# A change to a kernel

A Trainium2 kernel in raw Bass. Each change is traced through the code before it is run; then its result is given, and at the end why.

## The inputs

From the reference program:

~~~python
D_MODEL = 1024
BATCH = 1
SEQ = 512
DEPTH = 1
GRID_W = 64
CTX_LEN = 256
EPS = 1e-6
NA_HEADS = 8
HEAD_DIM = 64
NA_WIDTH = NA_HEADS * HEAD_DIM
NA_ROWS = 8
NA_COLS = 16
ROPE_THETA = 10000.0
SSD_HEADS = 8
SSD_HEAD_DIM = 64
SSD_WIDTH = SSD_HEADS * SSD_HEAD_DIM
SSD_GROUPS = 2
SSD_STATE = 128
SSD_CONV = 3
SSD_CHUNK = 128
GN = SSD_GROUPS * SSD_STATE
XBC_WIDTH = SSD_WIDTH + 2 * GN
MIX_WIDTH = NA_WIDTH + SSD_WIDTH
IN_WIDTH = 3 * NA_WIDTH + SSD_WIDTH + XBC_WIDTH + 2 * SSD_HEADS
D_FF = 2816
FFN_CONV = 3
DEPTH_2 = 2
N_META = 16
ATT_BLOCK = 128
ATT_HEADS = 16
ATT_HEAD_DIM = 64
DN_HEADS = 8
DN_HEAD_DIM = 128
DN_CONV = 4
DN_CHUNK = 64
FFN_DIM = 2816
N_ATTN_LAYERS = (DEPTH_2 + 1) // 2
N_DN_LAYERS = DEPTH_2 // 2
ATT_HD = ATT_HEADS * ATT_HEAD_DIM
DN_HD = DN_HEADS * DN_HEAD_DIM
ATT_IN = 4 * ATT_HD + ATT_HEADS
DN_IN = 4 * DN_HD + 2 * DN_HEADS
NEG = -1e30
_drawn_inputs = setup_inputs
def setup_inputs(seed=0):
    out = dict(first_inputs(seed))
    for name, value in second_inputs(seed + 1).items():
        if name != "x":
            out[name + "_2"] = value
    return out
def setup_inputs(seed=0):
    import zlib
    import numpy as np
    out = dict(_drawn_inputs(seed))
    spreads = {}
    factors = {'rpb': 3.511, 'ssd_conv_b': 7.49, 'ssd_d': 4.266, 'ffn_conv_b': 8.0}
    for name, (base, spread) in spreads.items():
        noise = np.random.default_rng([zlib.crc32(name.encode()), seed]).standard_normal(out[name].shape)
        drawn = base * np.exp(spread * noise) if base else spread * noise
        out[name] = __import__('jax').numpy.asarray(drawn.astype(out[name].dtype))
    for name, factor in factors.items():
        out[name] = (out[name] * factor).astype(out[name].dtype)
    return out
~~~

## The kernel

This version passes the check below. Parts that the changes do not touch are left out, as marked.

~~~python
from collections import deque, namedtuple
from contextlib import ExitStack
import numpy as np
import concourse.bass as bass
from concourse import mybir
F = mybir.dt.float32
R = mybir.dt.float32r
ALU = mybir.AluOpType
ACT = mybir.ActivationFunctionType
AX = mybir.AxisListType
D = 1024
KD = D // 128
S = 512
# ... lines 14 to 61 left out
    def at(self, sem, *event):
        return self.value[(sem, *event)]
    def up(self, sem, *event):
        self.sent[sem] += 1
        assert self.value[(sem, *event)] >= self.sent[sem], (sem, event)
        return self.handles[sem]
# ... lines 68 to 70 left out
    def up(self):
        self.n += 1
        return self.sem
# ... lines 74 to 76 left out
    def wait_ge(self, sem, value):
        if self.met.get(sem.name, 0) < value:
            self.eng.wait_ge(sem, value)
            self.met[sem.name] = value
# ... lines 81 to 89 left out
def program(nc, io):
    ctx = ExitStack()
    with ctx:
        handles = {n: ctx.enter_context(nc.semaphore(n)) for n in SEMS}
        sig = Signals(handles)
        at, up = sig.at, sig.up
# ... lines 96 to 100 left out
        ps = [ctx.enter_context(nc.psum_tensor(f"ps{i}", [128, 512], F)) for i in range(8)]
        MUL, ADD, SUB = ALU.mult, ALU.add, ALU.subtract
# ... lines 103 to 110 left out
        def put(kind, *ix, banks=0, of=4):
            plan.append((kind, *ix))
            if banks:
                banks_at[(kind, *ix)] = [next_bank(rings[of]) for _ in range(banks)]
            for name in SIGNALS.get(kind, "").split():
                sem, _, tag = name.partition("/")
                sig.mark(sem, kind, *ix, *([tag] if tag else []))
# ... lines 118 to 235 left out
        state = {"load": 0, "raw": 0, "cut": 0}
# ... lines 237 to 243 left out
        def cut_to(j, use):
            while state["cut"] <= j and state["raw"] < len(stream):
                kind, i = stream[state["raw"]]
# ... lines 247 to 259 left out
        def flush(before=1 << 30, now=1 << 30, spare=0):
# ... lines 261 to 512 left out
        ready_at = {}
        def sync_load(sp, w):
            def load(r):
                kind, i = stream[r]
# ... lines 517 to 535 left out
        def scalar_cut(ac, w):
            def cut(j):
# ... lines 538 to 541 left out
                elif slot_of[j] > 3:
                    w.wait_ge(s.lo_pool, at("lo_pool", "gated", 7))
# ... lines 544 to 546 left out
        def low_cut(eng, w, name):
            def cut(j):
# ... lines 549 to 552 left out
                eng.tensor_tensor(wl[slot_of[j]][:, 0:kc, :], raw[r % NRAW][:, 0:kc, :],
                                  wh[slot_of[j]][:, 0:kc, :].bitcast(F), SUB).then_inc(up(name, "cut", j), 1)
# ... lines 555 to 584 left out
        s1 = ExitStack()
# ... lines 586 to 696 left out
        def front_tensor(pe, w, held, free):
            def turn_x(i):
# ... lines 699 to 701 left out
                for h, b in enumerate(bank("turn_x", i)):
# ... lines 703 to 706 left out
                    ins.then_inc(up("turned", "turn_x", i, str(h)), 1)
# ... lines 708 to 735 left out
        def front_scalar(ac, w):
            def turn_x(i):
# ... lines 738 to 744 left out
                for h, b in enumerate(bank("turn_x", i)):
                    w.wait_ge(s.turned, at("turned", "turn_x", i, str(h)))
                    view = ps[b][:, 0:4 * n].rearrange("p (j n) -> p j n", j=4)
                    ac.activation(dst[:, 4 * h:4 * h + 4, t0:t0 + n], view,
                                  ACT.Copy).then_inc(up("copied", "turn_x", i, str(h)), 1)
# ... lines 750 to 768 left out
        def front_vector(dv, w, st):
# ... lines 770 to 795 left out
            def low1(c, x):
# ... lines 797 to 799 left out
                dv.scalar_tensor_tensor(out=hl[:, c, a:a + n], in0=sqb[i][:, 0:n], scalar=mod[:, c, g:g + 1],
                                        in1=hh[:, c, a:a + n].bitcast(F), op0=ADD,
                                        op1=SUB).then_inc(up("lo_dve", "low1", c, x), 1)
# ... lines 803 to 820 left out
        def front_gpsimd(po, w, st):
            def mod_(n):
# ... lines 823 to 830 left out
                po.tensor_tensor(x[:, 0:4, :], x[:, 0:4, :], x[:, 4:8, :], ADD).then_inc(st.up(), 1)
                w.wait_ge(st.sem, st.n)
                po.tensor_tensor(x[:, 0:2, :], x[:, 0:2, :], x[:, 2:4, :], ADD).then_inc(st.up(), 1)
# ... lines 834 to 858 left out
        otm = vflat[:, 0:2048].rearrange("p (m n) -> p m n", m=4)
# ... lines 860 to 940 left out
        def first_tensor(pe, w, held, free):
# ... lines 942 to 979 left out
            def na_turn(u):
                for e, b in enumerate(bank("na_turn", u)):
                    held(b)
                    w.wait_ge(s.exped, at("exped", "na_scores", u, str(e)))
# ... lines 984 to 986 left out
                    ins.then_inc(up("turned", "na_turn", u, str(e)), 1)
# ... lines 988 to 1006 left out
        def softplus_exp(ac, w, a, b, *of):
            w.wait_ge(s.sp_in, at("sp_in", *of, "0"))
            ac.activation(b, a, ACT.Exp).then_inc(up("sp_out", *of, "0"), 1)
# ... lines 1010 to 1016 left out
        def softplus_one(dv, w, a, b, exped, *of):
            w.wait_ge(s.sp_out, at("sp_out", *exped, "0"))
# ... lines 1019 to 1036 left out
        def first_scalar(ac, w):
# ... lines 1038 to 1087 left out
            def na_scores(u):
                for e in range(2):
                    i = 2 * u + e
                    x = sco[i % NSC]
                    w.wait_ge(s.maxed, at("maxed", "na_scores", u, str(e)))
                    ac.activation(x[:, :], x[:, :], ACT.Exp, bias=mx[:, i % 8:i % 8 + 1],
                                  accum_out=rs[:, i % 8:i % 8 + 1]).then_inc(up("exped", "na_scores", u, str(e)), 1)
            def na_turn(u):
                for e, b in enumerate(bank("na_turn", u)):
                    w.wait_ge(s.turned, at("turned", "na_turn", u, str(e)))
                    if u:
                        w.wait_ge(s.weighed, at("weighed", "na_values", u - 1))
                    ac.activation(pts[e], ps[b][:, :], ACT.Copy).then_inc(up("copied", "na_turn", u, str(e)), 1)
            def na_values(u):
# ... lines 1102 to 1104 left out
                ac.activation(otm[:, m, 128 * j:128 * j + 128], ps[b][:, 128:256],
# ... lines 1106 to 1110 left out
        def first_vector(dv, w, st):
# ... lines 1112 to 1140 left out
            def zero_pads():
                w.wait_ge(s.lo_dve, at("lo_dve", "low1", KD - 1, "c"))
# ... lines 1143 to 1154 left out
            def na_scores(u):
                w.wait_ge(s.scored, at("scored", "na_scores", u))
                w.wait_ge(s.biased, at("biased", "na_scores", u))
                for e, b in enumerate(bank("na_scores", u)):
                    i = 2 * u + e
                    x = sco[i % NSC]
                    if i >= NSC:
                        w.wait_ge(s.turned, at("turned", "na_turn", (i - NSC) // 2, str((i - NSC) % 2)))
# ... lines 1163 to 1166 left out
                    dv.tensor_reduce(mx[:, i % 8:i % 8 + 1], x[:, :], AX.X, ALU.max,
                                     negate=True).then_inc(up("maxed", "na_scores", u, str(e)), 1)
            def na_turn(u):
                w.wait_ge(s.exped, at("exped", "na_scores", u, "1"))
                dv.reciprocal(rs[:, 2 * u % 8:2 * u % 8 + 2], rs[:, 2 * u % 8:2 * u % 8 + 2]).then_inc(up("scaled", "na_turn", u), 1)
            def na_values(u):
                m, j = divmod(u, 4)
                b, = bank("na_values", u)
                o = otm[:, m, 128 * j:128 * j + 128]
                w.wait_ge(s.copied, at("copied", "na_values", u))
                dv.tensor_tensor(o, o, ps[b][:, 0:128], MUL).then_inc(up("scaled", "na_values", u), 1)
            return {"rope": rope, "dt_turn": dt_turn, "softplus": softplus_, "zero_pads": zero_pads, "conv": conv,
                    "na_scores": na_scores, "na_turn": na_turn, "na_values": na_values}
        def first_gpsimd(po, w, st):
            def na_scores(u):
# ... lines 1182 to 1185 left out
                for e in range(2):
                    if u >= 2:
                        w.wait_ge(s.maxed, at("maxed", "na_scores", u - 2, str(e)))
                    ins = po.tensor_tensor(bias[:, 2 * (u % 2) + e, :], rel[:, e, x0:x0 + 256], mask[:, j, :], ADD)
                ins.then_inc(up("biased", "na_scores", u), 1)
            return {"na_scores": na_scores}
        mh = ml = None
        sa.close()
        sa = ExitStack()
        mh = sbt(sa, "mh", [128, KD, S], R)
        ml = sbt(sa, "ml", [128, KD, S], R)
# ... lines 1197 to 1201 left out
        x1 = [qT[:, 2 * i:2 * i + 2, :] for i in range(2)]
# ... lines 1203 to 1209 left out
        Cs = [sbt(sb_, f"Cs{i}", [128, 512]) for i in range(4)]
# ... lines 1211 to 1213 left out
        s1.close()
# ... lines 1215 to 1221 left out
        fhl = sbt(sa, "fhl", [128, KD, S], R)
        fh = sbt(sa, "fh", [128, 8, S], R)
        fl = sbt(sa, "fl", [128, 8, S], R)
        gp = [sbt(sa, f"gp{i}", [128, S + 2]) for i in range(2)]
        gy = [sbt(sa, f"gy{i}", [128, S]) for i in range(2)]
# ... lines 1227 to 1236 stand in the diff
            "gp_zero": "pool_x", "fconv": "conved act_fn", "glu": "hi_set lo_dve",
        })
        def put_prep(u):
# ... lines 1240 to 1245 stand in the diff
            for k in ks:
# ... lines 1247 to 1258 stand in the diff
                            lambda m: [("scaled", "yout", 7, "b")], lambda m: "sq_dve",
                            [("biased", "na_scores", 15)])
        NORM_SSD = root_of(S, rstd[:, 0:S], ("sq_dve", "square", SQ_SSD, 3), 1.0 / 512, rstd[:, 0:S])
        for m in range(4):
            put_square(SQ_SSD, m)
        wo_j = first_of("wo")
# ... lines 1265 to 1272 left out
        def put_mixs_low(m):
            put("mixs_low", m)
            sig.mark("lo_pool" if m % 2 else "lo_dve", "mixs_low", m)
        for m in range(4):
            put("mixs", m)
            if m:
                put_mixs_low(m - 1)
# ... lines 1280 to 1286 stand in the diff
                          lambda m: "sq_dve" if m == KD - 1 else "sq_pool", [("normed", "mixs", 3)])
        NORM_1 = root_of(S, rstd[:, 0:S], ("sq_dve", "square", SQ_1, KD - 1), 1.0 / D, rstd[:, 0:S])
        down_j = first_of("down1", 2)
        SQ_2 = square_sum(S, rstd[:, 0:S], lambda m: xl[m], lambda m: [("took_d", "take", down_j + m)],
                          lambda m: "sq_dve" if m == KD - 1 else "sq_pool", [("normed", "norm2", KD - 1)])
# ... lines 1292 to 1297 left out
        gemm(("wo",), lambda j, m: put_square(SQ_1, m), tail=True, done=2)
# ... lines 1299 to 1305 left out
        put("gp_zero")
        def feed_up1(c):
            if c is not None and c < KD:
                put("norm2", c)
                take_sqb(("lo_dve", "low2", c), "norm2", c)
# ... lines 1311 to 1323 left out
        def by_rows(x):
            return x.rearrange("p (r w) -> p r w", w=64)
        def by_columns(x):
            return x.rearrange("p (w r) -> p r w", r=8)
# ... lines 1328 to 1333 left out
        def scan_tensor(pe, w, held, free):
            def rates1():
                b, b2 = bank("rates1")
# ... lines 1337 to 1339 left out
                w.wait_ge(s.scaled, at("scaled", "steps1"))
                pe.matmul(v[:, :, 0:8], C("upper"), dA[:, :, 0:8], start=True, stop=True)
                pe.matmul(v[:, :, 8:16], C("lower"), dA[:, :, 8:16], start=True,
                          stop=True).then_inc(up("multiplied", "rates1", "cum"), 1)
                pe.matmul(ps[b2][:, 0:96].rearrange("p (c h) -> p c h", h=16), C("ones"), dA[:, :, :], start=True,
                          stop=True).then_inc(up("multiplied", "rates1", "tot"), 1)
                free[b] = [(s.scaled, at("scaled", "rates1", "pos"))]
                free[b2] = [(s.exped, at("exped", "rates1", "cd"))]
            def turn_s(c):
                b, b2 = bank("turn_s", c)
# ... lines 1350 to 1353 left out
                ins.then_inc(up("turned", "turn_s", c, "0"), 1)
# ... lines 1355 to 1358 left out
                ins.then_inc(up("turned", "turn_s", c, "1"), 1)
                free[b] = [(s.copied, at("copied", "turn_s", c, "0"))]
                free[b2] = [(s.copied, at("copied", "turn_s", c, "1"))]
            def state_(k):
                d, c, _ = STATES[k]
                b, = bank("state", k)
                held(b)
                name = "pool_x" if d else "scaled"
                w.wait_ge(handles[name], at(name, "state", k))
                w.wait_ge(s.copied, at("copied", "turn_s", c, "1"))
# ... lines 1369 to 1371 left out
                ins.then_inc(up("multiplied", "state", k), 1)
                free[b] = [(s.h_run, at("h_run", "run", k))]
            def prep(u):
                c, g = divmod(u, 2)
                b, *bs = bank("prep", u)
                held(b)
                w.wait_ge(s.act_fn, at("act_fn", "silu_x", 1))
                pe.matmul(ps[b][:, 0:128], xbc[:, 4 + g, TOK[c]:TOK[c] + 128], xbc[:, 6 + g, TOK[c]:TOK[c] + 128],
                          start=True, stop=True).then_inc(up("multiplied", "prep", u, "cb"), 1)
                free[b] = [(s.scaled, at("scaled", "prep", u, "cb"))]
                for d, b in enumerate(bs):
                    held(b)
                    for e in range(4):
                        hd = 8 * d + 4 * g + e
# ... lines 1386 to 1398 stand in the diff
                    o = ps[b][64 * (e % 2):64 * (e % 2) + 64, 128 * (e // 2):128 * (e // 2) + 128]
                    hd = 4 * g + e
                    for d in range(2):
                        x = 2 * (u % 2) + d
                        pe.matmul(o, x1[c % 2][:, d, 64 * hd:64 * hd + 64], Ms[x][:, 128 * e:128 * e + 128],
                                  start=d == 0, stop=False)
                        ins = pe.matmul(o, Hst[:, d, c, 64 * hd:64 * hd + 64], Cs[x][:, 128 * e:128 * e + 128],
                                        start=False, stop=d == 1)
                ins.then_inc(up("weighed", "yout", u), 1)
                free[b] = [(s.scaled, at("scaled", "yout", u, "a1"))]
            return {"rates1": rates1, "turn_s": turn_s, "state": state_, "prep": prep, "yout": yout}
        def scan_scalar(ac, w):
            def mix(m):
                w.wait_ge(s.scaled, at("scaled", "na_values", 4 * m + 3))
                w.wait_ge(s.mm_done, at("mm_done", end_of("z") - 1))
                ac.activation(by_rows(mh[:, m, 0:S]), by_columns(otm[:, m, :]),
                              ACT.Copy).then_inc(up("hi_set", "mix", m), 1)
            def steps1():
                w.wait_ge(s.vec_in, 16)
                ac.activation(small[:, 16:32], col("a_log", 0, 16), ACT.Exp).then_inc(up("act_fn", "steps1"), 1)
            def rates1():
                v = ps[bank("rates1")[1]][:, 0:96].rearrange("p (c h) -> p c h", h=16)
                w.wait_ge(s.scaled, at("scaled", "rates1", "raw"))
                ac.activation(cdec[:, :, :], v, ACT.Exp).then_inc(up("exped", "rates1", "cd"), 1)
                ac.activation(wend[:, :, :], wend[:, :, :], ACT.Exp).then_inc(up("exped", "rates1", "we"), 1)
            def turn_s(c):
                b, b2 = bank("turn_s", c)
                w.wait_ge(s.turned, at("turned", "turn_s", c, "0"))
# ... lines 1427 to 1433 stand in the diff
                    for e in range(4):
# ... lines 1435 to 1446 stand in the diff
            def norm2(c):
                i, _ = sqb_at["norm2", c]
                w.wait_ge(s.normed, at("normed", "norm2", c))
                ac.activation(fhh[:, c, :], sqb[i][:, 0:S], ACT.Identity, bias=mod[:, SH2 + c, 0:1],
                              scale=1.0).then_inc(up("hi_set", "norm2", c), 1)
            def take_up1(j):
# ... lines 1453 to 1457 left out
                w.wait_ge(s.pool_x, at("pool_x", "gp_zero"))
# ... lines 1459 to 1463 left out
                ac.activation(gy[f % 2][:, :], gy[f % 2][:, :], ACT.Silu).then_inc(up("act_fn", "fconv", f), 1)
            def glu(f):
                g = next(i for i, (g0, gn) in enumerate(GROUPS) if f < g0 + gn)
                j = first_of("up1", g) + 2 * (f - GROUPS[g][0]) + 1
                w.wait_ge(s.took_d, at("took_d", "take", j))
# ... lines 1469 to 1481 stand in the diff
                dv.scalar_tensor_tensor(out=dA[:, :, :], in0=dts[:, :, :], scalar=-1.0,
                                        in1=small[:, 16:32].unsqueeze(1).broadcast_to([128, 6, 16]), op0=MUL,
                                        op1=MUL).then_inc(up("scaled", "steps1"), 1)
            def rates1():
                v = [ps[b][:, 0:96].rearrange("p (c h) -> p c h", h=16) for b in bank("rates1")]
                w.wait_ge(s.multiplied, at("multiplied", "rates1", "cum"))
                dv.tensor_scalar(ncum[:, :, :], v[0], -1.0, None, MUL).then_inc(up("scaled", "rates1", "neg"), 1)
                dv.tensor_copy(cumc[:, :, :], v[0]).then_inc(up("scaled", "rates1", "pos"), 1)
                w.wait_ge(s.multiplied, at("multiplied", "rates1", "tot"))
                w.wait_ge(s.scaled, at("scaled", "rates1", "neg"))
                dv.tensor_tensor(wend[:, :, :], v[1], ncum[:, :, :], ADD).then_inc(up("scaled", "rates1", "raw"), 1)
                w.wait_ge(s.exped, at("exped", "rates1", "we"))
                dv.tensor_tensor(wend[:, :, :], wend[:, :, :], dts[:, :, :],
                                 MUL).then_inc(up("scaled", "rates1", "we"), 1)
            def state_(k):
# ... lines 1497 to 1499 left out
                w.wait_ge(s.copied, at("copied", "turn_s", c, "0"))
                w.wait_ge(s.scaled, at("scaled", "rates1", "we"))
                if k >= 4:
                    w.wait_ge(s.multiplied, at("multiplied", "state", k - 4))
                dv.tensor_tensor(heads(xw[k % 4][:, :]), heads(xtm[:, c, :]), over(wend[:, c, 0:8], 64),
                                 MUL).then_inc(up("scaled", "state", k), 1)
            def run(k):
                d, c, first = STATES[k]
                b, = bank("state", k)
                if first:
                    w.wait_ge(s.multiplied, at("multiplied", "state", k))
                    dv.tensor_copy(Hrun[:, d, :], ps[b][:, :]).then_inc(up("h_run", "run", k), 1)
# ... lines 1512 to 1515 left out
                w.wait_ge(s.h_run, at("h_run", "run", k - 2))
                w.wait_ge(s.exped, at("exped", "rates1", "cd"))
                dv.tensor_tensor(heads(now), heads(was), over(cdec[:, c, 8 * d:8 * d + 8], 64), MUL).then_inc(st.up(), 1)
                w.wait_ge(st.sem, st.n)
                w.wait_ge(s.multiplied, at("multiplied", "state", k))
                dv.tensor_tensor(now, now, ps[b][:, :], ADD).then_inc(up("h_run", "run", k), 1)
            def prep(u):
                c, g = divmod(u, 2)
# ... lines 1524 to 1530 stand in the diff
                for d, b in enumerate(bs):
# ... lines 1532 to 1553 stand in the diff
                w.wait_ge(s.weighed, at("weighed", "yout", u))
                w.wait_ge(s.act_fn, at("act_fn", "silu_z"))
                if u:
                    w.wait_ge(s.scaled, at("scaled", "yout", u - 1, "b"))
                for j in range(2):
                    m = 2 * g + j
                    dv.scalar_tensor_tensor(out=yt[:, j, :], in0=xbc[:, m, TOK[c]:TOK[c] + 128], scalar=col("ssd_d", m),
                                            in1=ps[b][:, 128 * j:128 * j + 128], op0=MUL,
                                            op1=ADD).then_inc(up("scaled", "yout", u, f"a{j}"), 1)
                dst = zs[:, 2 * g:2 * g + 2, 128 * c:128 * c + 128]
                w.wait_ge(s.scaled, at("scaled", "yout", u, "a1"))
                dv.tensor_tensor(dst, dst, yt[:, :, :], MUL).then_inc(up("scaled", "yout", u, "b"), 1)
            def mixs(m):
                w.wait_ge(s.rstd_a, at("rstd_a", "spread", NORM_SSD))
                w.wait_ge(s.scaled, at("scaled", "yout", 7, "b"))
                w.wait_ge(s.squared, at("squared", "square", SQ_SSD, 3))
                dv.scalar_tensor_tensor(out=zs[:, m, :], in0=zs[:, m, :], scalar=col("ssd_norm_w", m),
                                        in1=rstd[:, 0:S], op0=MUL, op1=MUL).then_inc(up("normed", "mixs", m), 1)
            def mixs_low(m):
                if m % 2 == 0:
                    w.wait_ge(s.hi_set, at("hi_set", "mixs", m))
                    w.wait_ge(s.normed, at("normed", "mixs", m))
                    dv.tensor_tensor(ml[:, 4 + m, :], zs[:, m, :], mh[:, 4 + m, :].bitcast(F),
                                     SUB).then_inc(up("lo_dve", "mixs_low", m), 1)
            def take_gated(j):
                p = panels[j]
                n = p.m if p.stage == "wo" else 24 + p.m
# ... lines 1581 to 1600 left out
            def low2(c):
# ... lines 1602 to 1604 left out
                dv.scalar_tensor_tensor(out=fhl[:, c, :], in0=sqb[i][:, 0:S], scalar=mod[:, SH2 + c, 0:1],
                                        in1=fhh[:, c, :].bitcast(F), op0=ADD,
                                        op1=SUB).then_inc(up("lo_dve", "low2", c), 1)
            def fconv(f):
# ... lines 1609 to 1612 left out
                if f >= 2:
                    w.wait_ge(s.hi_set, at("hi_set", "glu", f - 2))
                    w.wait_ge(s.lo_dve, at("lo_dve", "glu", f - 2))
# ... lines 1616 to 1629 left out
                dv.tensor_tensor(gy[f % 2][:, :], gy[f % 2][:, :], evac(j)[0][0],
                                 MUL).then_inc(up("took_d", "take", j), 1)
            def glu(f):
                g = next(i for i, (g0, gn) in enumerate(GROUPS) if f < g0 + gn)
                k = f - GROUPS[g][0]
                w.wait_ge(s.hi_set, at("hi_set", "glu", f))
# ... lines 1636 to 1642 stand in the diff
            def x1_(c):
                i = c % 2
                w.wait_ge(s.copied, at("copied", "turn_s", c, "0"))
                if c >= 2:
                    w.wait_ge(s.weighed, at("weighed", "yout", 2 * (c - 2) + 1))
                for d in range(2):
                    ins = po.tensor_tensor(heads(x1[i][:, d, :]), heads(xtm[:, c, :]),
                                           over(dts[:, c, 8 * d:8 * d + 8], 64), MUL)
                ins.then_inc(up("pool_x", "x1", c), 1)
            def state_(k):
                d, c, _ = STATES[k]
                if not d:
                    return
                w.wait_ge(s.copied, at("copied", "turn_s", c, "0"))
                w.wait_ge(s.scaled, at("scaled", "rates1", "we"))
                if k >= 4:
# ... lines 1659 to 1672 stand in the diff
                    po.tensor_tensor(ml[:, 4 + m, :], zs[:, m, :], mh[:, 4 + m, :].bitcast(F),
                                     SUB).then_inc(up("lo_pool", "mixs_low", m), 1)
            def gp_zero():
# ... lines 1676 to 1682 stand in the diff
        s1 = ExitStack()
        acc0 = sbt(s1, "acc0", [128, KD, L])
        hh0 = sbt(s1, "hh0", [128, KD, L], R)
        hl0 = sbt(s1, "hl0", [128, KD, L], R)
        sa = ExitStack()
# ... lines 1688 to 1723 left out
        s1.close()
        s1 = ExitStack()
        with ExitStack() as st:
            spent = [sbt(st, f"dspent{i}", [128, 8, L], R) for i in range(2)][1]
        dk = sbt(s1, "dk", [128, 8, L])
        dv_ = sbt(s1, "dv", [128, 8, L])
# ... lines 1730 to 1755 left out
        fhh1 = sbt(s1, "fhh1", [128, KD, L], R)
        fhl1 = sbt(s1, "fhl1", [128, KD, L], R)
        for got, to in zip(ffn_and_slots(1), (ffn, wide_at)):
            to.append(got)
        outb = [sbt(s1, f"outb{i}", [128, D]) for i in range(4)]
        s1.close()
# ... lines 1762 to 1789 left out
        def x_done(q, c):
            return ("pool_x" if on_pool(q, c) else "step_x", "x", q, c)
        def put_x(q, c):
# ... lines 1793 to 1795 left out
            sig.mark("pool_x" if on_pool(q, c) else "step_x", "x", q, c)
# ... lines 1797 to 1838 left out
        SIGNALS.update({
            "high": "hi_set", "low": "lo_dve", "rowsq": "squared", "rows": "summed", "ffn_zero": "pool_x",
            "uconv0": "copied conved act_fn", "uconv1": "copied conved normed hi_set lo_pool",
        })
        def conv_ffn(n, a, q):
# ... lines 1844 to 1861 left out
            ready_at[up_] = lambda p, k: [("lo_dve", "low", a, k)]
            ready_at[down] = lambda p, k: [("lo_pool", "uconv1", n, GROUPS[p.group][0] + k)]
        KEYS = tiles_of(L)
        P_AT = [0, 528, 928, 1200, 1344]
        ASPLIT = [(0, 0, 16), (1, 0, 144), (2, 0, 272), (3, 0, 400), (4, 0, 400), (4, 400, 128)]
        BSPLIT = [(0, 0, 264), (0, 264, 264), (1, 128, 400), (2, 256, 272), (3, 384, 144), (4, 512, 16)]
        SIGNALS.update({
            "log_gates": "turned scaled sp_in/0 sp_out/0", "gates_log": "sp_in/1 sp_out/1", "gates_end": "sp_done",
            "cumulated": "turned copied/0 copied/1 scaled", "split_c": "turned hi_set copied lo_dve",
# ... lines 1871 to 2100 left out
        for c0 in range(0, KD, 4):
# ... lines 2102 to 2104 left out
        def second_sync(sp, w):
# ... lines 2106 to 2108 left out
            def turn_out(c0, i):
                o = outb[i][:, 128 * c0:128 * c0 + 512]
                w.wait_ge(handles[out_by(c0, i)], at(out_by(c0, i), "turn_out", c0, i))
                sp.dma_start(io["out"][0, 128 * i:128 * i + 128, 128 * c0:128 * c0 + 512], o).then_inc(s.out_d, 16)
            return {"lev_load": lev_load, "turn_out": turn_out}
        def last16_tensor(pe, w, held, free, kind, x, j, event):
# ... lines 2115 to 2121 left out
            ins.then_inc(up("turned", kind), 1)
# ... lines 2123 to 2125 left out
        def forget_tensor(pe, w, held, free):
# ... lines 2127 to 2165 left out
            def row_max(p, i):
# ... lines 2167 to 2171 left out
                w.wait_ge(s.lo_dve, at("lo_dve", "split_c"))
# ... lines 2173 to 2218 left out
            def mixing(p, half):
# ... lines 2220 to 2223 left out
                w.wait_ge(s.exped, at("exped", "weights", p, 5 if half else 3))
# ... lines 2225 to 2247 left out
        def forget_scalar(ac, w):
# ... lines 2249 to 2305 left out
            def weights(p, i):
                k, q0, wide = BSPLIT[i]
                t0, tn = KEYS[k]
                c0 = P_AT[k] + q0 - t0
# ... lines 2310 to 2316 left out
                ins.then_inc(up("exped", "weights", p, i), 1)
# ... lines 2318 to 2338 left out
        def scaled_by_rstd(dv, w, j, a, part_=slice(0, 128)):
# ... lines 2340 to 2343 left out
        def forget_vector(dv, w, st):
# ... lines 2345 to 2366 left out
                dv.tensor_tensor_scan(cT[:, :], one, cT[:, :], 0.0, MUL, ADD).then_inc(up("scaled", "cumulated"), 1)
            def att_consts():
# ... lines 2369 to 2374 left out
                dv.tensor_copy(sel[:, :], inv[:, 0:16]).then_inc(up("lo_dve", "att_consts"), 1)
            def split_c():
# ... lines 2377 to 2379 left out
                dv.tensor_tensor(c2[96:112, :], cT[:, :], c2[0:16, :].bitcast(F),
                                 SUB).then_inc(up("lo_dve", "split_c"), 1)
# ... lines 2382 to 2388 left out
            def take_sig(j):
                p = panels[j].group
                if p >= 2:
                    w.wait_ge(s.hi_set, at("hi_set", "gated", p - 2))
                    w.wait_ge(s.lo_pool, at("lo_pool", "gated", p - 2))
                scaled_by_rstd(dv, w, j, aog[p % 2])
            def pair_norm(p, m):
# ... lines 2396 to 2399 left out
                w.wait_ge(s.lo_dve, at("lo_dve", "att_consts"))
# ... lines 2401 to 2453 left out
        def forget_gpsimd(po, w, st):
            def gated(pr):
                w.wait_ge(s.hi_set, at("hi_set", "gated", pr))
                po.tensor_tensor(ol0[:, pr, :], aog[pr % 2][:, :], oh0[:, pr, :].bitcast(F),
                                 SUB).then_inc(up("lo_pool", "gated", pr), 1)
            return {"gated": gated}
        def stream_scalar(ac, w):
# ... lines 2461 to 2482 left out
            def uconv(n, f, par):
                kind = f"uconv{par}"
# ... lines 2485 to 2489 left out
                if f >= 2 and par == 0:
                    w.wait_ge(s.lo_pool, at("lo_pool", "uconv1", n, f - 2))
# ... lines 2492 to 2494 left out
                ac.activation(y[:, t], fp[par][:, t], ACT.Copy,
                              scale=col(f"f{n}c0", f + NF * par)).then_inc(up("copied", kind, n, f), 1)
                if par == 0:
                    w.wait_ge(s.conved, at("conved", kind, n, f))
                    ac.activation(y[:, t], y[:, t], ACT.Gelu_apprx_tanh).then_inc(up("act_fn", kind, n, f), 1)
                    return
                w.wait_ge(s.normed, at("normed", kind, n, f))
                if g:
                    w.wait_ge(s.mm_done, at("mm_done", end_of(f"down{n + 2}", g - 1) - 1))
                ac.activation(ffn[n][0][0][:, k, t], fy[2 * (f % 2)][:, t],
                              ACT.Copy).then_inc(up("hi_set", kind, n, f), 1)
# ... lines 2506 to 2509 left out
            def turn_out(c0, i):
                if out_by(c0, i) == "copied":
                    w.wait_ge(s.turned, at("turned", "turn_out", c0, i))
                    ac.activation(outb[i][:, 128 * c0:128 * c0 + 512], ps[bank("turn_out", c0, i)[0]][:, :],
                                  ACT.Copy).then_inc(up("copied", "turn_out", c0, i), 1)
# ... lines 2515 to 2517 left out
        def stream_tensor(pe, w, held, free):
# ... lines 2519 to 2529 left out
            def turn_out(c0, i):
# ... lines 2531 to 2538 left out
                ins.then_inc(up("turned", "turn_out", c0, i), 1)
                free[b] = [(handles[out_by(c0, i)], at(out_by(c0, i), "turn_out", c0, i))]
            return {"rows": rows, "turn_out": turn_out}
        def stream_vector(dv, w, st):
# ... lines 2543 to 2558 left out
            def low_(a, c):
# ... lines 2560 to 2563 left out
                dv.scalar_tensor_tensor(out=low[:, c, :], in0=xa[c], scalar=col(name, c), in1=high[:, c, :].bitcast(F),
                                        op0=MUL, op1=SUB).then_inc(up("lo_dve", "low", a, c), 1)
            def take_up(j):
# ... lines 2567 to 2569 left out
                if n == 0:
                    w.wait_ge(s.pool_x, at("pool_x", "ffn_zero", n))
# ... lines 2572 to 2576 left out
            def uconv(n, f, par):
                kind = f"uconv{par}"
                _, fp, fy = ffn[n]
                y, u, t0 = fy[2 * (f % 2) + par][:, SEEN[n]], fp[par], SEEN[n].start
                w.wait_ge(s.copied, at("copied", kind, n, f))
# ... lines 2582 to 2584 left out
                dv.scalar_tensor_tensor(out=y, in0=u[:, 2 + t0:2 + L], scalar=col(f"f{n}c2", f + NF * par), in1=y,
                                        op0=MUL, op1=ADD).then_inc(up("conved", kind, n, f), 1)
                if par:
                    g = fy[2 * (f % 2)][:, SEEN[n]]
                    w.wait_ge(s.conved, at("conved", kind, n, f))
                    w.wait_ge(s.act_fn, at("act_fn", "uconv0", n, f))
                    dv.tensor_tensor(g, g, y, MUL).then_inc(up("normed", kind, n, f), 1)
# ... lines 2592 to 2595 left out
            def turn_out(c0, i):
                if out_by(c0, i) == "scaled":
                    w.wait_ge(s.turned, at("turned", "turn_out", c0, i))
                    dv.tensor_copy(outb[i][:, 128 * c0:128 * c0 + 512],
                                   ps[bank("turn_out", c0, i)[0]][:, :]).then_inc(up("scaled", "turn_out", c0, i), 1)
# ... lines 2601 to 3058 left out
                dv.tensor_tensor(low, r, high.bitcast(F), SUB).then_inc(up("lo_dve", "froot", G), 1)
# ... lines 3060 to 3156 left out
                dv.tensor_tensor(y, y, ogT[:, m, :], MUL).then_inc(up("scaled", "fmul", G, e), 1)
                w.wait_ge(s.hi_set, at("hi_set", "fmul", G, e))
                dv.tensor_tensor(ol1[:, m, :], y, oh1[:, m, :].bitcast(F), SUB).then_inc(up("lo_dve", "fmul", G, e), 1)
# ... lines 3160 to 3174 left out
                po.tensor_tensor(u.qv, u.qv, u.ex(), MUL).then_inc(up("pool_x", "ub", G, n), 1)
# ... lines 3176 to 3182 left out
                po.tensor_tensor(y, y, ogT[:, m, :], MUL).then_inc(up("pool_x", "fmul", G, e), 1)
# ... lines 3184 to 3336 left out
~~~

## The check

Each version is built for the chip and then run in the instruction-level simulator with its race detector on. The run must end, and the outputs must be finite and agree with the reference within bounds. A version can fail by a data race, a semaphore race, a deadlock, NaN or inf, wrong values, a read of memory that it has not written, or a refusal by the build. The simulator fills memory that was never written with NaN and refuses most reads of bytes that still belong to an earlier tile. The race detector takes semaphore waits and drains, with what follows from them, as order. Queue order serves between TensorE's matmuls and transposes, except in the row-tile case below; on another engine it does not order a compute instruction's write after an earlier compute instruction's read, whatever the distance. It also counts as data races, when nothing orders them, two engines on one PSUM bank and 32-partition quadrant, reads included; two matmuls from different row tiles of one tiling mode into one bank and quadrant; and two Pool instructions in which different Q7 cores both read or both write the same 16 partitions, the cores being counted from each operand's start partition. A wait on an engine's compute instruction covers its earlier compute instructions. Most reads of SBUF or PSUM bytes last written under another tensor's name are refused, padding included.

## Change 1, to the kernel above

~~~diff
--- before.py
+++ after.py
@@ -1227,10 +1227,10 @@
         sa.close()
         operand["wo"], operand["up1"], operand["down1"] = (mh, ml), (fhh, fhl), (fh, fl)
         SIGNALS.update({
-            "mix": "hi_set lo_dve",
+            "mix": "hi_set lo_pool",
             "turn_s": "turned/0 turned/1 copied/0 copied/1",
-            "prep": "multiplied/cb multiplied/0 multiplied/1 scaled/cb scaled/0 scaled/1 exped/s0 exped/s1 exped/c0 exped/c1"
-                    " scaled/m0 scaled/m1 pool_x/c0 pool_x/c1",
+            "prep": "multiplied/cb multiplied/0 multiplied/1 scaled/cb scaled/0 scaled/1",
+            "decay_s": "exped/0 exped/1", "decay_c": "exped/0 exped/1 pool_x/0 pool_x/1", "masked": "scaled/0 scaled/1",
             "x1": "pool_x", "state": "multiplied", "run": "h_run",
             "yout": "weighed scaled/a0 scaled/a1 scaled/b",
             "mixs": "normed hi_set", "gain2": "scaled", "norm2": "normed hi_set", "low2": "lo_dve",
@@ -1240,6 +1240,8 @@
             if u % 2 == 0:
                 put("x1", u // 2)
             put("prep", u, banks=3, of=8)
+            for kind in ("decay_s", "decay_c") if u < 6 else ("decay_c", "decay_s"):
+                put(kind, u)
         for turned, ks in (((4, 5), (0, 1)), ((0,), (2, 3)), ((3,), (4, 5)), ((1, 2), (6, 7, 8, 9))):
             for c in turned:
                 put("turn_s", c, banks=2, of=8)
@@ -1247,12 +1249,15 @@
                 sig.mark("pool_x" if k % 2 else "scaled", "state", k)
                 put("state", k, banks=1, of=8)
                 put("run", k)
-        put_prep(0)
-        put_prep(1)
+        for u in range(2):
+            put_prep(u)
+            put("masked", u)
         for u in range(8):
             if u < 6:
                 put_prep(u + 2)
             put("yout", u, banks=1, of=8)
+            if u < 6:
+                put("masked", u + 2)
             if u % 2 == 0:
                 put("mix", u // 2)
         SQ_SSD = square_sum(S, rstd[:, 0:S], lambda m: zs[:, m, :],
@@ -1280,7 +1285,7 @@
         put_mixs_low(3)
         def mixs_low(m):
             return ("lo_pool" if m % 2 else "lo_dve", "mixs_low", m)
-        ready_at["wo"] = lambda p, k: [("hi_set", "mix", 3), ("lo_dve", "mix", 3)] if k < 4 else [mixs_low(k - 4)]
+        ready_at["wo"] = lambda p, k: [("hi_set", "mix", 3), ("lo_pool", "mix", 3)] if k < 4 else [mixs_low(k - 4)]
         ready_at["up1"] = lambda p, k: [("lo_dve", "low2", k)]
         ready_at["down1"] = lambda p, k: [("lo_dve", "glu", GROUPS[p.group][0] + k)]
         SQ_1 = square_sum(S, rstd[:, 0:S], lambda m: xl[m], lambda m: [("took_d", "take", wo_j + m)],
@@ -1386,13 +1391,13 @@
                         ins = pe.matmul(ps[b][:, 128 * e:128 * e + 128], dA[:, c, hd:hd + 1].to_broadcast([128, 128]),
                                         C(TRI[d]), start=True, stop=True)
                     ins.then_inc(up("multiplied", "prep", u, str(d)), 1)
-                    free[b] = [(s.exped, at("exped", "prep", u, f"c{d}"))]
+                    free[b] = [(s.exped, at("exped", "decay_c", u, str(d)))]
             def yout(u):
                 c, g = divmod(u, 2)
                 b, = bank("yout", u)
                 held(b)
-                w.wait_ge(s.pool_x, at("pool_x", "prep", u, "c1"))
-                w.wait_ge(s.scaled, at("scaled", "prep", u, "m1"))
+                w.wait_ge(s.pool_x, at("pool_x", "decay_c", u, "1"))
+                w.wait_ge(s.scaled, at("scaled", "masked", u, "1"))
                 for d in range(2):
                     w.wait_ge(s.h_run, at("h_run", "run", 2 * ORDERS[d].index(c) - 2 + d))
                 for e in range(4):
@@ -1427,7 +1432,7 @@
                 ac.activation(xtm[:, c, :], ps[b][:, :], ACT.Copy).then_inc(up("copied", "turn_s", c, "0"), 1)
                 w.wait_ge(s.turned, at("turned", "turn_s", c, "1"))
                 ac.activation(Btm[:, c, :], ps[b2][:, 0:256], ACT.Copy).then_inc(up("copied", "turn_s", c, "1"), 1)
-            def prep(u):
+            def decay_s(u):
                 c, g = divmod(u, 2)
                 for d in range(2):
                     w.wait_ge(s.scaled, at("scaled", "prep", u, str(d)))
@@ -1435,12 +1440,14 @@
                         hd = 8 * d + 4 * g + e
                         ins = ac.activation(seg[d][:, 128 * e:128 * e + 128], seg[d][:, 128 * e:128 * e + 128], ACT.Exp,
                                             bias=ncum[:, c, hd:hd + 1])
-                    ins.then_inc(up("exped", "prep", u, f"s{d}"), 1)
+                    ins.then_inc(up("exped", "decay_s", u, str(d)), 1)
+            def decay_c(u):
                 for d, b in enumerate(bank("prep", u)[1:]):
                     x = 2 * (u % 2) + d
+                    w.wait_ge(s.scaled, at("scaled", "prep", u, str(d)))
                     if u >= 2:
                         w.wait_ge(s.weighed, at("weighed", "yout", u - 2))
-                    ac.activation(Cs[x][:, :], ps[b][:, :], ACT.Exp).then_inc(up("exped", "prep", u, f"c{d}"), 1)
+                    ac.activation(Cs[x][:, :], ps[b][:, :], ACT.Exp).then_inc(up("exped", "decay_c", u, str(d)), 1)
             def mixs(m):
                 w.wait_ge(s.normed, at("normed", "mixs", m))
                 ac.activation(mh[:, 4 + m, :], zs[:, m, :], ACT.Copy).then_inc(up("hi_set", "mixs", m), 1)
@@ -1469,13 +1476,10 @@
                 if g:
                     w.wait_ge(s.mm_done, at("mm_done", end_of("down1", g - 1) - 1))
                 ac.activation(fh[:, f - GROUPS[g][0], :], gy[f % 2][:, :], ACT.Copy).then_inc(up("hi_set", "glu", f), 1)
-            return {"mix": mix, "steps1": steps1, "rates1": rates1, "turn_s": turn_s, "prep": prep, "mixs": mixs,
+            return {"mix": mix, "steps1": steps1, "rates1": rates1, "turn_s": turn_s, "decay_s": decay_s,
+                    "decay_c": decay_c, "mixs": mixs,
                     "norm2": norm2, "fconv": fconv, "glu": glu}, {"up1": take_up1}
         def scan_vector(dv, w, st):
-            def mix(m):
-                w.wait_ge(s.hi_set, at("hi_set", "mix", m))
-                dv.tensor_tensor(by_rows(ml[:, m, 0:S]), by_columns(otm[:, m, :]), by_rows(mh[:, m, 0:S]).bitcast(F),
-                                 SUB).then_inc(up("lo_dve", "mix", m), 1)
             def steps1():
                 w.wait_ge(s.act_fn, at("act_fn", "steps1"))
                 w.wait_ge(s.sp_done, at("sp_done", "softplus", 0))
@@ -1524,7 +1528,7 @@
                 b, *bs = bank("prep", u)
                 w.wait_ge(s.multiplied, at("multiplied", "prep", u, "cb"))
                 if u >= 2:
-                    w.wait_ge(s.scaled, at("scaled", "prep", u - 2, "m1"))
+                    w.wait_ge(s.scaled, at("scaled", "masked", u - 2, "1"))
                 dv.tensor_tensor(CBm[u % 2][:, :, :], ps[b][:, 0:128].unsqueeze(1).broadcast_to([128, 2, 128]),
                                  C("upper", 128, 256).rearrange("p (d n) -> p d n", d=2),
                                  MUL).then_inc(up("scaled", "prep", u, "cb"), 1)
@@ -1532,22 +1536,23 @@
                     w.wait_ge(s.multiplied, at("multiplied", "prep", u, str(d)))
                     w.wait_ge(s.scaled, at("scaled", "rates1", "pos"))
                     if u:
-                        w.wait_ge(s.scaled, at("scaled", "prep", u - 1, f"m{d}"))
+                        w.wait_ge(s.scaled, at("scaled", "masked", u - 1, str(d)))
                     a = 8 * d + 4 * g
                     dv.tensor_tensor(four(seg[d][:, :]), four(ps[b][:, :]),
                                      cumc[:, c, a:a + 4].unsqueeze(2).broadcast_to([128, 4, 128]),
                                      ALU.min).then_inc(up("scaled", "prep", u, str(d)), 1)
+            def masked(u):
                 w.wait_ge(s.scaled, at("scaled", "prep", u, "cb"))
                 for d in range(2):
                     x = 2 * (u % 2) + d
-                    w.wait_ge(s.exped, at("exped", "prep", u, f"s{d}"))
+                    w.wait_ge(s.exped, at("exped", "decay_s", u, str(d)))
                     if u >= 2:
                         w.wait_ge(s.weighed, at("weighed", "yout", u - 2))
                     if u < 2:
                         w.wait_ge(s.multiplied, at("multiplied", "state", 9))
                     dv.tensor_tensor(four(Ms[x][:, :]), four(seg[d][:, :]),
                                      CBm[u % 2][:, d, :].unsqueeze(1).broadcast_to([128, 4, 128]),
-                                     MUL).then_inc(up("scaled", "prep", u, f"m{d}"), 1)
+                                     MUL).then_inc(up("scaled", "masked", u, str(d)), 1)
             def yout(u):
                 c, g = divmod(u, 2)
                 b, = bank("yout", u)
@@ -1636,7 +1641,7 @@
                 w.wait_ge(s.took_d, at("took_d", "take", first_of("up1", g) + 2 * k + 1))
                 dv.tensor_tensor(fl[:, k, :], gy[f % 2][:, :], fh[:, k, :].bitcast(F),
                                  SUB).then_inc(up("lo_dve", "glu", f), 1)
-            return {"mix": mix, "steps1": steps1, "rates1": rates1, "state": state_, "run": run, "prep": prep, "yout": yout,
+            return {"steps1": steps1, "rates1": rates1, "state": state_, "run": run, "prep": prep, "masked": masked, "yout": yout,
                     "mixs": mixs, "mixs_low": mixs_low, "gain2": gain2, "norm2": norm2, "low2": low2, "fconv": fconv, "glu": glu}, {
                 "wo": take_gated, "down1": take_gated, "up1": take_up1}
         def scan_gpsimd(po, w, st):
@@ -1659,14 +1664,18 @@
                     w.wait_ge(s.multiplied, at("multiplied", "state", k - 4))
                 po.tensor_tensor(heads(xw[k % 4][:, :]), heads(xtm[:, c, :]), over(wend[:, c, 8:16], 64),
                                  MUL).then_inc(up("pool_x", "state", k), 1)
-            def prep(u):
+            def mix(m):
+                w.wait_ge(s.hi_set, at("hi_set", "mix", m))
+                po.tensor_tensor(by_rows(ml[:, m, 0:S]), by_columns(otm[:, m, :]), by_rows(mh[:, m, 0:S]).bitcast(F),
+                                 SUB).then_inc(up("lo_pool", "mix", m), 1)
+            def decay_c(u):
                 c, g = divmod(u, 2)
                 for d in range(2):
                     x = 2 * (u % 2) + d
-                    w.wait_ge(s.exped, at("exped", "prep", u, f"c{d}"))
+                    w.wait_ge(s.exped, at("exped", "decay_c", u, str(d)))
                     po.tensor_tensor(four(Cs[x][:, :]), four(Cs[x][:, :]),
                                      xbc[:, 6 + g, TOK[c]:TOK[c] + 128].unsqueeze(1).broadcast_to([128, 4, 128]),
-                                     MUL).then_inc(up("pool_x", "prep", u, f"c{d}"), 1)
+                                     MUL).then_inc(up("pool_x", "decay_c", u, str(d)), 1)
             def mixs_low(m):
                 if m % 2:
                     w.wait_ge(s.hi_set, at("hi_set", "mixs", m))
@@ -1676,7 +1685,7 @@
                 w.wait_ge(s.scaled, at("scaled", "gain2"))
                 po.memset(gp[0][:, :], 0.0)
                 po.memset(gp[1][:, :], 0.0).then_inc(up("pool_x", "gp_zero"), 1)
-            return {"x1": x1_, "state": state_, "prep": prep, "mixs_low": mixs_low, "gp_zero": gp_zero}
+            return {"mix": mix, "x1": x1_, "state": state_, "decay_c": decay_c, "mixs_low": mixs_low, "gp_zero": gp_zero}
         xa = [xT[:, c, :] for c in range(KD)]
         s2 = ExitStack()
         ssum = sbt(s2, "ssum", [128, L])
~~~

### Trace

**Step 1. Hunks in order.**
- SIGNALS: "mix" goes from hi_set+lo_dve to hi_set+lo_pool. "prep" is split into prep, decay_s, decay_c and masked.
- put_prep: puts decay_s then decay_c for u < 6, and the reverse for u = 6, 7.
- Plan: masked(0) and masked(1) follow their preps, then masked(u+2) comes after yout(u).
- ready_at["wo"]: the k < 4 wait becomes ("lo_pool", "mix", 3).
- TensorE: free[] of the decay banks and the two yout waits are renamed.
- ScalarE: prep is split in two, and decay_c gains a wait on scaled prep(u, d).
- VectorE: mix is removed, and prep is cut into prep and masked (seg, CBm, Ms).
- Pool: mix is added (ml, otm, mh), and prep is renamed decay_c (Cs).
- Handler dictionaries follow.

**Step 2. Do marks and increments keep one order?** `put` marks each kind's signals when it is put, and `up` asserts `value >= sent`. For u = 0 exped gets decay_s 0, 1, then decay_c 0, 1, and ScalarE issues them so. For u = 6 `("decay_c", "decay_s")` turns both round together. pool_x gets x1, then decay_c 0, 1, all from Pool. On scaled the order is prep 0 cb, 0, 1; masked 0: 0, 1; prep 1; masked 1; prep 2; yout 0 a0, a1, b; masked 2, the order of VectorE's functions. lo_pool gets mix 0 to 3, then mixs_low 1 and 3, all from Pool. The printed lo_dve increments all come from VectorE. No semaphore gains a second incrementing engine.

**Step 3. Queues by hand.**
- TensorE: prep 0, prep 1, prep 2, yout 0, prep 3, yout 1, prep 4, yout 2, ..., prep 7, yout 5, yout 6, yout 7.
- VectorE: prep 0, masked 0, prep 1, masked 1, prep 2, yout 0, masked 2, prep 3, yout 1, masked 3, ..., prep 7, yout 5, masked 7, yout 6, yout 7.
- ScalarE: s0 c0 s1 c1 s2 c2 mix0 s3 c3 s4 c4 mix1 s5 c5 c6 s6 mix2 c7 s7 mix3.
- Pool: x1(0) c0 c1 x1(1) c2 mix0 c3 x1(2) c4 mix1 c5 x1(3) c6 mix2 c7 mix3.

**Step 4. Can the queues block each other?** First trip: yout 0 on TensorE waits for masked 0 "1" and Pool's decay_c 0 "1". Both depend only on prep 0, and masked 0 also on `state 9`, put earlier. ScalarE's c2 waits for weighed yout 0, and nothing before TensorE's yout 0 needs c2.

Middle: prep 4 on VectorE waits for masked 2 "1" and masked 3, both before it. Masked 4 waits for s4 and weighed yout 2, which needs masked 2 and Pool c2.

Last: c6 comes before s6 and waits for weighed yout 4. That needs masked 4 (put in trip 2, needing s4) and Pool c4. It needs neither s6 nor masked 6. c7 waits for yout 5, which needs masked 5 and s5. Each edge points backward in the plan. Pool's x1(2) waits for yout 1, which needs c1 and masked 1, also backward. No cycle appears.

**Step 5. Bank ring.** Relative to its starting point, prep 0 takes 0,1,2; prep 1 3,4,5; prep 2 6,7,0; yout 0 1; prep 3 2,3,4; yout 1 5; prep 4 6,7,0; yout 2 1. Yout 0 needs bank 1, freed by exped decay_c 0 "0". Prep 4 needs 7 and 0, freed by decay_c 2, which waits for yout 0, before prep 4 on TensorE. Prep 5 needs 3 and 4, freed by decay_c 3, which waits for yout 1. In the last trips yout 6 and 7 take 6 and 7, from prep 6's cb and decay 0. Of the youts, decay_c 6 waits only for yout 4. All can be freed.

**Step 6. VectorE against ScalarE on a decay bank.** VectorE's prep reads `ps[b]` for the minimum, and ScalarE's decay_c reads the same bank. The PSUM page counts two such reads in one bank and quadrant as a collision. With c6 before s6, the wait formerly inherited from the seg exponentials would be missing. The added `w.wait_ge(s.scaled, at("scaled", "prep", u, str(d)))` supplies it for each d. It also makes `free[b]`, which names only the exped of decay_c, cover VectorE's read. While ScalarE reads the bank of d = 0, VectorE reads that of d = 1, another bank.

**Step 7. seg.** Only two exist, indexed by d. Prep u overwrites seg[d] after `at("scaled", "masked", u - 1, str(d))`. That masked read itself waited for exped decay_s(u-1, d). So prep 2 in front of yout 0 is safe, because masked 1 has already been issued and is waited for. decay_s waits for scaled prep(u, d), and masked waits for exped decay_s(u, d). For u = 6, decay_c does not touch seg.

**Step 8. CBm, Ms, Cs.** CBm[u%2] is rewritten by prep u after masked(u-2) "1". Masked waits for prep's cb before reading. Two copies suffice: before masked 2, prep 2 is the only new write of CBm[0]. Ms[x] is written after weighed yout(u-2), or after state 9 for u < 2. Cs[x] is written by ScalarE after weighed yout(u-2). TensorE had waited for Pool's decay_c(u-2) "1", so the earlier Pool pass is covered too. Pool then waits for its own exped. TensorE waits for both final products.

**Step 9. mix on Pool: legal, and ordered with its sources?** The operands are all SBUF, three dims, partitions 0 to 127 for each, with steps in the free dim only; Pool's mixs_low already writes ml in float32r from a bitcast mh. The 8-word step of by_columns costs time only. mh is awaited through hi_set mix m. otm was finished by na_values 4m+3, which ScalarE awaited before that increment. Is ml's old memory quiet? ScalarE's mix 0 stands behind c2 and so behind weighed yout 0, Pool c0, masked 0 and everything before those, plus z's mm_done. All of that reaches Pool through hi_set. Pool's own earlier accesses before c0 return along this chain.

**Step 10. Who consumes or overwrites after Pool's mix?** TensorE's wo waits for hi_set and lo_pool mix 3, and mix 3 covers 0 to 2 on the same engine. The printed later reuse by gp_zero follows `gain2`, apparently after wo is taken; norm2 and low2 likewise.

One cover is lost: scaled yout 7 "b" used to stand after VectorE's mix 3, and now implies neither Pool's nor ScalarE's mix 3. One user of that wait is SQ_SSD, whose scratch is named in lines left out; VectorE's mixs is another. Its extra wait is ("biased", "na_scores", 15), which hints at the bias or rel area rather than otm. mixs writes zs in place and mixs_low writes ml rows 4 to 7, disjoint from mix's rows 0 to 3. The deciding allocation is not printed, so it stays an open risk without a finding.

**Step 11. Names.** Every printed use of the old prep tags (s, c, m) and of lo_dve mix is renamed. A use in an unseen line would stop the build, but none is shown.

**Step 12. Weighing.** No printed line yields a race, cycle or wrong value. The riskiest new access is Pool's read of otm and write of ml. It is closed by `hi_set mix m` before it and ("lo_pool", "mix", 3) before wo. The second riskiest is decay_c ahead of decay_s, closed by the added scaled wait. The residue is a data race on otm through unseen scratch placement. The forecast is a pass.

Verdict before the run: it passes the check (chance of passing: 84 in 100).

### Result

The version passed the check. It also gave the right result on a Trainium2 chip.

## Why change 1 passed

A near version failed with a data race:

~~~text
PsumBankConflict: PSUM bank conflict (core 0): Activation READ(ps3) and the earlier DVE READ(ps3) both use PSUM bank 3, partitions 0-31, and nothing orders them: the earlier instruction is DVE instruction #382 and engine Activation is only synchronized with DVE instructions through #375.
Prior Instruction I-23028 : DVE TensorTensor wait:S[scaled]>=87 out=[dt.float32@t_seg0_set:[[512, 128], [1, 512]]] in=[dt.float32@ps3_set:[[512, 128], [1, 512]], dt.float32@t_cumc_set+48:[[96, 128], [1, 4], [0, 128]]] op=AluOpType.min  update:S[scaled]++1
[cut]
~~~

From that version to this one:

~~~diff
--- before.py
+++ after.py
@@ -1445,5 +1445,5 @@
                 for d, b in enumerate(bank("prep", u)[1:]):
                     x = 2 * (u % 2) + d
-                    w.wait_ge(s.multiplied, at("multiplied", "prep", u, str(d)))
+                    w.wait_ge(s.scaled, at("scaled", "prep", u, str(d)))
                     if u >= 2:
                         w.wait_ge(s.weighed, at("weighed", "yout", u - 2))
~~~

The easiest place to break is ScalarE's `decay_c(u)`. It reads the bank `ps[b]` that VectorE's `prep(u)` also reads for `ALU.min`. For u < 6, `decay_s` is issued first, and its wait on scaled `prep` u covers that read.

The order `("decay_c", "decay_s")` for u = 6 and 7 removes this cover. There `w.wait_ge(s.scaled, at("scaled", "prep", u, str(d)))` inside `decay_c` supplies it. The same wait lets `free[b]`, which names only exped `decay_c`, stand for both readers before TensorE reuses the bank.

The near version waited on `multiplied` there, which proves only that TensorE's write is done. Its message pairs an Activation READ of ps3 with DVE #382, whose output is seg0, so d = 0. Activation was synchronized with DVE only through #375. The trip must be u = 6 or 7, since `decay_s` covers the others.

The deciding rule is in the message and in the Trainium skill's PSUM page: two engines on one bank and quadrant collide, reads against reads included. In the earlier kernel one ScalarE `prep` waited on scaled for both d before any Cs exponential.

The other moves hold by `hi_set` before Pool's `mix`, by `("lo_pool", "mix", 3)` before wo, and by the `masked` waits on seg and CBm.

The trace in hindsight. The forecast was right. Step 6 decided it: it found that c6 before s6 loses the inherited wait and named the added scaled wait, which is exactly what the near version lacks.

One sentence of step 4 is false: "Each edge points backward in the plan." `decay_c(u)` waits for `at("weighed", "yout", u - 2)`, and the loop puts `put_prep(u + 2)` before `yout` u, so c2 to c7 each wait for a yout that is put after them. No cycle follows, because those youts need only earlier `decay_c` and `masked` work, as the step's own cases show. The queues of step 3 and the ring positions of step 5, recounted, agree with the code; the ring's absolute start is not printed.

Step 10 rested on left-out lines: the scratch of `SQ_SSD`, and "apparently after wo is taken" for `gp_zero`. The pass settles both for the simulator's checks. Step 11's doubt about unseen uses of old tags is settled by the build. Step 12 ranked Pool's `mix` above the decay bank, although the near run failed on the latter.

To carry over. When one engine's block is split and its halves are swapped for some trips, check which waits the later half inherited from the earlier. For a PSUM bank and quadrant read by two engines, the second reader must be ordered after the first reader, not only after the matmul.
